# A change to a kernel

A Trainium2 kernel in Tile. Each change is traced through the code before it is run; then its result is given, and at the end why.

## The inputs

From the reference program:

~~~python
D_MODEL = 1024
BATCH = 1
SEQ = 256
DEPTH = 4
GRID_W = 64
CTX_LEN = 256
N_MIXERS = 3
GDN_HEADS = 8
GDN_DK = 128
GDN_DV = 128
GDN_WIDTH = GDN_HEADS * GDN_DK
GDN_CHUNK = 64
SHORT_CONV = 3
SCONV_WIDTH = D_MODEL
DIFF_HEADS = 8
DIFF_DH = D_MODEL // (2 * DIFF_HEADS)
DIFF_DV = 2 * DIFF_DH
DIFF_WIDTH = DIFF_HEADS * DIFF_DV
Q_BLOCK = 128
ROPE_BASE = 10000.0
D_FF = 4 * D_MODEL
N_ADA = 6
EPS = 1e-6
N_A = (DEPTH + 2) // 3
N_B = (DEPTH + 1) // 3
N_C = DEPTH // 3
kernel_name = 'hybrid_gdn_shortconv_diffattn_dit'
F32 = jnp.float32
_drawn_inputs = setup_inputs
def setup_inputs(seed: int = 0) -> dict:
    key = jax.random.key(seed)
    ks = jax.random.split(key, 24)
    D = D_MODEL
    def nrm(k, shape, s):
        return jax.random.normal(k, shape, F32) * s
    gdn_cols = 4 * GDN_WIDTH + 4 * GDN_HEADS
    dt = jnp.exp(jax.random.uniform(ks[13], (N_A, 2, GDN_HEADS), F32, math.log(1e-3), math.log(1e-1)))
    return {
        'x': nrm(ks[0], (BATCH, SEQ, D), 1.0),
        'c': nrm(ks[1], (BATCH, D), 1.0),
        'ctx': nrm(ks[2], (BATCH, CTX_LEN, D), 1.0),
        'c_ctx': nrm(ks[3], (D,), 1.0),
        'norm1_g': 1.0 + nrm(ks[4], (DEPTH, D), 0.02),
        'norm2_g': 1.0 + nrm(ks[5], (DEPTH, D), 0.02),
        'ada_w': nrm(ks[6], (DEPTH, D, N_ADA * D), 0.5 * D ** -0.5),
        'ada_b': nrm(ks[7], (DEPTH, N_ADA * D), 0.02),
        'mlp_w1': nrm(ks[8], (DEPTH, D, D_FF), D ** -0.5),
        'mlp_w2': nrm(ks[9], (DEPTH, D_FF, D), D_FF ** -0.5),
        'gdn_w_in': nrm(ks[10], (N_A, D, gdn_cols), D ** -0.5),
        'gdn_conv': nrm(ks[11], (N_A, SHORT_CONV, 3 * GDN_WIDTH), SHORT_CONV ** -0.5),
        'gdn_a_log': jnp.log(jax.random.uniform(ks[12], (N_A, 2, GDN_HEADS), F32, 1.0, 16.0)),
        'gdn_dt_bias': dt + jnp.log(-jnp.expm1(-dt)),
        'gdn_norm_g': 1.0 + nrm(ks[14], (N_A, GDN_DV), 0.02),
        'gdn_w_out': nrm(ks[15], (N_A, GDN_WIDTH, D), GDN_WIDTH ** -0.5),
        'sconv_w_in': nrm(ks[16], (N_B, D, 3 * SCONV_WIDTH), D ** -0.5),
        'sconv_conv': nrm(ks[17], (N_B, SHORT_CONV, SCONV_WIDTH), SHORT_CONV ** -0.5),
        'sconv_w_out': nrm(ks[18], (N_B, SCONV_WIDTH, D), SCONV_WIDTH ** -0.5),
        'diff_w_in': nrm(ks[19], (N_C, D, 3 * DIFF_WIDTH), D ** -0.5),
        'diff_lambda': nrm(ks[20], (N_C, 4, DIFF_DH), 0.1),
        'diff_norm_g': 1.0 + nrm(ks[21], (N_C, DIFF_DV), 0.02),
        'diff_w_out': nrm(ks[22], (N_C, DIFF_WIDTH, D), DIFF_WIDTH ** -0.5),
        'final_g': 1.0 + nrm(ks[23], (D,), 0.02),
    }
def setup_inputs(seed=0):
    import zlib
    import numpy as np
    out = dict(_drawn_inputs(seed))
    spreads = {}
    factors = {'norm1_g': 3.675,
     'norm2_g': 3.224,
     'gdn_norm_g': 8.0,
     'diff_lambda': 2.877,
     'diff_norm_g': 8.0,
     'final_g': 2.907}
    for name, (base, spread) in spreads.items():
        noise = np.random.default_rng([zlib.crc32(name.encode()), seed]).standard_normal(out[name].shape)
        drawn = base * np.exp(spread * noise) if base else spread * noise
        out[name] = __import__('jax').numpy.asarray(drawn.astype(out[name].dtype))
    for name, factor in factors.items():
        out[name] = (out[name] * factor).astype(out[name].dtype)
    return out
~~~

## The kernel

This version passes the check below. Parts that the changes do not touch are left out, as marked.

~~~python
import math
from collections import deque
from contextlib import ExitStack
import numpy as np
import concourse.bass as bass
import concourse.tile as tile
from concourse import mybir
F32 = mybir.dt.float32
F32R = mybir.dt.float32r
F16 = mybir.dt.float16
BF16 = mybir.dt.bfloat16
U8 = mybir.dt.uint8
# ... lines 13 to 16 left out
P = 128
# ... lines 18 to 20 left out
TT = 2 * T
NB = TT // P
H = 8
# ... lines 24 to 30 left out
LAT = dict(PE=197.0, ACT=150.0, DVE=145.0, POOL=80.0)
# ... lines 32 to 43 left out
class Event:
    def __init__(self, on=False):
        self.on = on
TABLES = {AF.Exp: "natural_log_exp_and_others", AF.Ln: "natural_log_exp_and_others", AF.Silu: "silu_and_others"}
class Issue:
    TABLE = 1283.0
    AHEAD = 50.0
    def __init__(self, nc):
        self.nc = nc
        self.clk = dict(PE=0.0, ACT=0.0, DVE=0.0, POOL=0.0, DMA=0.0)
# ... lines 54 to 60 left out
    def tile(self, pool, tag, shape, dt=F32, bufs=1, hold=False):
        self.n += 1
        t = pool.tile(shape, dt, tag=tag, name=f"{tag}_{self.n}", bufs=bufs)
        ring = self.rings.setdefault((id(pool), tag), deque())
        nm = t.name
        self.birth[nm] = 0.0
        if hold:
            self.held.add(nm)
        if len(ring) >= bufs:
            free = [x for x in ring if x not in self.held]
            if not free:
                raise RuntimeError(f"no free slot for {tag}")
            old = min(free, key=self.idle) if hold else ring[0]
            ring.remove(old)
            self.birth[nm] = self.idle(old)
            self.birth.pop(old, None)
            self.rt.pop(old, None)
            self.ft.pop(old, None)
        ring.append(nm)
        self.rt[nm] = {}
        self.ft[nm] = {}
        return t
# ... lines 83 to 85 left out
    def slot(self, pool, tag, bufs, n=1):
        ring = self.rings.get((id(pool), tag), ())
        n -= bufs - len(ring)
        if n <= 0:
            return 0.0
        idle = sorted(self.idle(x) for x in ring if x not in self.held)
# ... lines 92 to 102 left out
    def check(self, nm):
        if nm not in self.birth:
            raise RuntimeError(f"{nm} is used after its slot was handed on")
# ... lines 106 to 131 left out
    def swap_cost(self, op):
        want = TABLES.get(op.func)
        return self.TABLE if want and want != self.loaded else 0.0
    def do(self, op):
# ... lines 136 to 138 left out
        if self.swap_cost(op):
# ... lines 140 to 165 left out
    def mm(self, out, lhsT, rhs, start, stop, **k):
        n, m = self._n(rhs), self._n(lhsT)
        dt = lhsT.dtype
        if dt == F32R:
            c = n * 0.4167 + 2 if n >= 256 else 215
        elif dt == F32:
            c = n * 1.67 + 5 if n > 64 else 426
        else:
            c = n * 0.4167 + 2
        op = Op("PE", c, [out], [lhsT, rhs], lambda: self.nc.tensor.matmul(out, lhsT=lhsT, rhs=rhs, start=start, stop=stop, **k), LAT["PE"])
        op.pre = m * (0.84 if dt in (F32, F32R) else 0.21)
        if k and k["tile_position"][1]:
            op.cost, op.pre = 20, 0.0
        return op
# ... lines 180 to 183 left out
    def act(self, out, in_, func, bias=0.0, scale=1.0, accum_out=None):
        ptr = [x for x in (bias, scale) if not isinstance(x, float)]
        c = self._n(in_) / 1.2 + (51 if self._ps(in_) else 93) + 93 * len(ptr)
        k = {} if accum_out is None else dict(accum_out=accum_out)
# ... lines 188 to 207 left out
    def vts(self, out, in0, s1, s2, op0, op1=None):
        k = {} if op1 is None else dict(op1=op1)
# ... lines 210 to 232 left out
    def spawn(self, gen, prio):
        self.seq += 1
        e = Strand(prio, self.seq, gen)
        self.tasks.append(e)
        self.step(e)
        return e
    def step(self, e):
        try:
            e.item = next(e.gen)
            e.r = 0.0
        except StopIteration:
            self.tasks.remove(e)
    def due(self, deps):
        t = 0.0
        for d in deps or ():
            if isinstance(d, float):
                v = d
            elif isinstance(d, Event):
                v = 0.0 if d.on else BIG
            elif callable(d):
                v = d()
            else:
                v = self.when(d)
            t = max(t, v)
        return t
    def start(self, e):
        op = e.item
        if not isinstance(op, Op):
            return max(e.r, self.clk["PE"] + self.AHEAD)
        t = self.clk[op.eng]
        if op.alt is not None:
# ... lines 264 to 270 stand in the diff
                if not isinstance(e.item, Op):
                    e.r = self.due(e.item)
                elif e.r >= BIG:
                    e.r = self.ready(e.item)
            while True:
                best = min(self.tasks, key=lambda e: (self.start(e), e.prio, e.seq))
                if best.r >= BIG:
                    raise RuntimeError("strands wait for each other")
                if isinstance(best.item, Op):
                    r = self.ready(best.item)
                    if r > best.r:
                        best.r = r
                        continue
                break
            if isinstance(best.item, Op):
                self.do(best.item)
            self.seq += 1
            best.seq = self.seq
            self.step(best)
# ... lines 290 to 298 stand in the diff
        pool = lambda name, bufs, **k: ctx.enter_context(tc.tile_pool(name=name, bufs=bufs, **k))
        self.cp = pool("cp", 1)
        self.wp = pool("wp", 1)
        self.sp = pool("sp", 1)
        self.psp = pool("psp", 1, space=PSUM)
        self.wlist, self.wt, self.wsplit, self.wraw, self.wdone = [], {}, 0, 0, -1
        self.mods = {}
        self.spare_dve = 0
    def const(self, name, shape, dt=F32):
        return self.I.tile(self.cp, name, shape, dt)
    def mm_slot(self):
        return lambda: self.I.slot(self.psp, "mm", 3)
    def mm_ps(self):
        return self.I.tile(self.psp, "mm", [P, TT], F32, 3, True)
    def ch_slot(self):
# ... lines 314 to 319 stand in the diff
    def pump_raw(self):
        while self.wraw < len(self.wlist) and self.wraw < self.wsplit + self.RAW:
            ap, kc, cols = self.wlist[self.wraw]
            r = self.I.tile(self.wp, "raw", [P, kc, cols], F32, self.RAW)
            self.I.load(r, ap)
            self.wt[self.wraw] = r
            self.wraw += 1
    def splitter(self):
        I = self.I
        for n, (ap, kc, cols) in enumerate(self.wlist):
            self.pump_raw()
            yield [lambda: BIG if n > self.wdone + self.NW else 0.0, self.wt[n],
                   lambda: I.slot(self.wp, "whi", self.NW) - 300.0]
            raw = self.wt[n]
            hi = I.tile(self.wp, "whi", [P, kc, cols], F32R, self.NW)
            lo = I.tile(self.wp, "wlo", [P, kc, cols], F32R, self.NW)
            yield I.acopy(hi, raw)
            if self.spare_dve:
                yield I.ptt(lo, raw, hi.bitcast(F32), ALU.subtract)
            else:
                yield I.vtt(lo, raw, hi.bitcast(F32), ALU.subtract)
            self.wt[n] = (hi, lo)
# ... lines 342 to 349 left out
        I, nc, a = self.I, self.nc, self.a
# ... lines 351 to 360 left out
    def more_consts(self):
        self.begun.on = True
        I, a = self.I, self.a
# ... lines 364 to 368 left out
        self.I.spawn(self.splitter(), 1)
    def views(self):
        I, a = self.I, self.a
# ... lines 372 to 386 left out
        I.do(I.psel(self.ident, self.ident, [[1, P]], ALU.is_equal, 0.0, 0, -1))
        self.ident16 = self.const("ident16", [P, P], F16)
        I.do(I.vcopy(self.ident16, self.ident))
        self.identb = self.const("identb", [P, P], BF16)
        I.do(I.vcopy(self.identb, self.ident))
        self.ones = self.const("ones", [P, P])
        I.do(I.memset(self.ones, 1.0))
        self.eps = self.const("eps", [P, 1])
        I.do(I.memset(self.eps, EPS))
        self.sel = self.const("selb", [96, 16], BF16)
        self.tri, self.mask = [], []
        for d in range(2):
            x = self.const(f"tri{d}", [P, P])
            I.do(I.psel(x, self.ones, [[1 - 2 * d, P]], ALU.is_ge, 0.0, 0, 2 * d - 1))
            self.tri.append(x)
            m = self.const(f"mask{d}", [P, P], BF16)
            I.do(I.vts(m, x, -1.0, 1e30, ALU.add, ALU.mult))
            self.mask.append(m)
        self.lev = self.const("lev", [P, LEVELS, 2, P], U8)
    def ada_all(self):
        yield []
        self.mods[0] = self.I.tile(self.sp, "mod", [P, 48, 2], F32, 2)
# ... lines 409 to 416 stand in the diff
        self.phase = part
        self.ada_prio()
    def ada_rows(self, i, pool, ev):
        I, todo, raws = self.I, deque(range(48)), deque()
        mod = self.mods[i] = I.tile(self.sp, "mod", [P, 48, 2], F32, 2)
        s = I.tile(pool, "adas", [P, 2, D])
        I.load(s, self.a["cvb"])
        def fetch():
            if todo:
                w = I.tile(pool, "adat", [P, D], F32, 4)
                I.load(w, self.a["ada_wT"][i - 1, todo.popleft()])
                raws.append(w)
        for _ in range(3):
            fetch()
        for r in range(2):
            yield I.act(s[:, r, :], s[:, r, :], AF.Silu)
        for m in range(48):
            w = raws.popleft()
            for r in range(2):
                junk = I.tile(pool, "adaj", [P, D], BF16)
                yield I.dot(mod[:, m, r:r + 1], junk, w, s[:, r, :], self.ada_b[:, i, m:m + 1])
# ... lines 438 to 450 stand in the diff
            yield [t]
            yield I.vcopy(out, t)
    def ada(self, i, qs, pool, bufs, first=None):
        I, mod = self.I, self.mods[i]
        raws = deque()
        todo = deque((q, kk) for q in qs for kk in range(2))
        def fetch():
            if todo:
                q, kk = todo.popleft()
                w = I.tile(pool, "adaw", [P, 4, 256], F32, bufs)
                I.load(w, self.a["ada_w"][q, kk])
                raws.append(w)
        for n in range(bufs):
            if n == 4 and first:
                first()
            fetch()
        for q in qs:
            self.ada_q = q
            self.ada_prio()
            yield [raws[0], self.ch_slot()]
            ps = self.ch_ps()
            for kk in range(2):
                w = raws[0]
                if kk:
                    yield [w]
                raws.popleft()
                for j in range(4):
                    I.do(I.mm(ps[32 * j:32 * j + 32, 0:256], self.s32[:, 4 * kk + j, :], w[:, j, :],
                              kk == 0, kk == 1, tile_position=(0, 32 * j)))
                fetch()
            I.spawn(self.ada_fin(i, q, ps), 4)
    def ada_fin(self, i, q, ps):
        I, mod = self.I, self.mods[i]
# ... lines 484 to 487 left out
        yield [rows, self.ch_slot()]
        pt = self.ch_ps()
# ... lines 490 to 497 left out
        self.ada_ev[i][q].on = True
    def gain(self, i, which, A, k):
        c0 = 8 + 24 * which
        yield self.I.stt(A[:, k:k + 2, :], self.mods[i][:, c0 + k:c0 + k + 2, :], 1.0,
                   self.ng[which][:, i, k:k + 2, None].to_broadcast([P, 2, 2]), ALU.add, ALU.mult)
    def rstd(self, out, ps, n):
        yield self.I.act(out, ps, AF.Ln, scale=1.0 / n, bias=self.eps[:, 0:1])
        yield self.I.act(out, out, AF.Exp, scale=-0.5)
    def square_in(self, st, k, half):
        I = self.I
# ... lines 508 to 520 left out
        if st["left"][half] == 0:
            st["ev"][half].on = True
# ... lines 523 to 526 left out
    def norm_state(self):
        return dict(n=[0, 0], left=[NCH, NCH], acc=[None, None], ev=[Event(), Event()])
    def norm_rs(self, st, half):
        I = self.I
        yield [st["ev"][half]]
        yield [st["acc"][half], self.ch_slot()]
        ps = self.ch_ps()
        yield I.mm(ps[:, 0:T], self.ones, st["acc"][half], True, True)
# ... lines 535 to 538 left out
    def norm_strand(self, i, which, st, half, h):
        I = self.I
        yield from self.norm_rs(st, half)
        rs, r, c = st["rs"][half], 1 - half, HALF[half]
        if "A" not in st:
            st["A"] = I.tile(self.sp, f"gain{which}", [P, NCH, 2])
            st["Ak"] = set()
        A = st["A"]
        late = None
        for k in range(NCH):
            q = 12 * which + k // 2
            yield [self.ada_ev[i][q], self.ada_ev[i][q + 4], self.tmp_slot(half)]
            mod = self.mods[i]
            if k // 2 not in st["Ak"]:
                st["Ak"].add(k // 2)
                yield from self.gain(i, which, A, k - k % 2)
            tmp = self.norm_tmp(half)
            yield I.stt(tmp, self.x[k][:, c], A[:, k, r:r + 1], rs, ALU.mult, ALU.mult)
            B = mod[:, 24 * which + k, r:r + 1]
            yield I.act(h[0][k][:, c], tmp, AF.Identity, bias=B)
            if late:
                yield I.stt(*late)
                I.rel(late[1])
            late = (h[1][k][:, c], tmp, B, h[0][k][:, c].bitcast(F32), ALU.add, ALU.subtract)
        yield I.stt(*late)
        I.rel(late[1])
        st["hev"][half].on = True
        if half:
            self.spare_dve -= 1
    def norm_start(self, i, which, st, halves=(0, 1)):
        I = self.I
        h = ([], [])
        for k in range(NCH):
            h[0].append(I.tile(self.sp, f"hh{k}", [P, TT], F32R))
            h[1].append(I.tile(self.sp, f"hl{k}", [P, TT], F32R))
        self.spare_dve += 1
# ... lines 575 to 581 stand in the diff
        yield mm(ps, ah, bl, False, False)
        yield mm(ps, al, bh, False, last)
    def block(self, wn, rhs, kc, cols, ps, s=slice(0, P), m=P, off=0):
        c = slice(cols.start - off, cols.stop - off)
        yield [self.have(wn)]
        wh, wl = self.wt[wn]
        for k in range(kc):
            yield [wh, wl, rhs[0][k][:, c], rhs[1][k][:, c]]
            yield from self.prod(ps[0:m, cols], wh[:, k, s], wl[:, k, s], rhs[0][k][:, c], rhs[1][k][:, c], k == 0, k == kc - 1)
    def joint(self, st, wns, rhs, halves):
        group = []
        for n, wn in enumerate(wns):
            yield [self.mm_slot() if n < 3 else self.ch_slot()]
            group.append((wn, self.mm_ps() if n < 3 else self.ch_ps()))
        for half in halves:
            c = HALF[half]
            for k in range(NCH):
                for wn, ps in group:
                    yield [self.have(wn)]
                    wh, wl = self.wt[wn]
                    m = wh.shape[-1]
                    yield [wh, wl, rhs[0][k][:, c], rhs[1][k][:, c]]
                    yield from self.prod(ps[0:m, c], wh[:, k, :], wl[:, k, :], rhs[0][k][:, c], rhs[1][k][:, c], k == 0, k == NCH - 1)
# ... lines 605 to 609 left out
    def residual(self, i, c0, m, ps, halves, st=None):
        I = self.I
        yield [self.ada_ev[i][(c0 + m) // 2]]
        mod = self.mods[i]
        for half in halves:
# ... lines 615 to 621 left out
    def proj_rounds(self, i, wn, kc, mb, rhs, t0, c0, st, off=0):
        I = self.I
# ... lines 624 to 627 left out
        for q, hs, last in rounds:
            cols = slice(hs[0] * T, (hs[-1] + 1) * T)
            for mm in range(mb):
                yield [self.mm_slot()]
                ps = self.mm_ps()
                yield from self.block(wn[q], rhs, kc, cols, ps, slice(mm * P, mm * P + P), P, off)
                I.spawn(self.residual(i, c0, q * mb + mm, ps, hs, st), 2)
# ... lines 635 to 648 left out
    def mlp(self, i, t0, st, nst, pl):
        I = self.I
# ... lines 651 to 654 left out
        with self.tc.tile_pool(name=f"mlp{i}", bufs=1) as up:
            us = {}
            ada = Event(i + 1 == self.depth)
            if not ada.on:
                I.spawn(self.ada_rows(i + 1, up, ada), 5000)
# ... lines 660 to 672 left out
            for f in range(nf):
                u_tiles(f)
                m0 = 0
                if f == 0:
                    for m, ps in enumerate(pss):
                        I.spawn(u_fin(0, m, ps), 2)
                    m0 = 4
                for m in range(m0, 4):
                    yield [self.mm_slot()]
                    ps = self.mm_ps()
                    yield from self.block(pl[0, f][m], h, NCH, cols, ps)
                    self.done(pl[0, f][m])
                    I.spawn(u_fin(f, m, ps), 2)
# ... lines 686 to 690 left out
            yield [ada]
    def conv_edges(self, u, src, w, halves):
        I = self.I
# ... lines 694 to 705 left out
    def sconv_mixer(self, i, j, st, nst, pl):
        I = self.I
        h = st["h"]
        pss = yield from self.joint(st, [pl[1, 0], pl[2, 0], pl[0, 0], pl[1, 1]], h, (0, 1))
        with self.tc.tile_pool(name=f"sc{i}", bufs=1) as sc:
            yh = [I.tile(sc, f"yh{m}", [P, TT], F32R) for m in range(NCH)]
            yl = [I.tile(sc, f"yl{m}", [P, TT], F32R) for m in range(NCH)]
            r3 = lambda t: t.rearrange("p (a t) -> p a t", a=2)
            def fin(m, pcg, phv, pbg):
                yield [pcg, lambda: I.slot(sc, "cg", 2), lambda: I.slot(sc, "cu", 2)]
                cg = I.tile(sc, "cg", [P, TT], F32, 2, True)
                yield I.acopy(cg, pcg)
                I.rel(pcg)
                z = I.tile(sc, "cz", [P, TT], F32, 2, True)
                u = I.tile(sc, "cu", [P, TT], F32, 2, True)
                yield I.vtt(z, phv, cg, ALU.mult)
                I.rel(phv)
                w = self.sconv[:, m, :]
                yield I.act(u, z, AF.Copy, scale=w[:, 1:2])
                yield from self.conv_edges(r3(u), r3(z), w, (0, 1))
                yield I.vtt(z, pbg, u, ALU.mult)
                I.rel(pbg)
                yield from self.split_into(yh[m], yl[m], z)
                I.rel(cg, z, u)
            for m in range(NCH):
                if m == 0:
                    I.spawn(fin(m, *pss[0:3]), 2)
# ... lines 733 to 740 stand in the diff
                I.spawn(fin(m, *pss), 2)
            self.norm_start(i, 1, nst)
            yield from self.proj_rounds(i, [pl[3, m] for m in range(NCH)], NCH, 1, (yh, yl), 0, 16, nst)
    ORDER = ("k0 k1 g0 g1 k2 k3 g2 r0 k4 g3 g4 k5 k6 g5 r1 k7 g6 r2 g7 r3".split(),
             "k0 k1 g0 k2 g1 g2 g3 k3 k4 g4 r0 g5 g6 k5 k6 k7 r1 g7 r2 r3".split())
    def gdn_plan(self, j):
        w, pl = self.a["gdn_w_in"][j], {}
        for s in self.ORDER[j]:
            n = int(s[1])
            if s[0] == "k":
                pl[s] = [self.plan(w[n, p], NCH, P) for p in range(3)]
                if n == 0:
                    pl["ab"] = self.plan(self.a["gdn_w_ab"][j], NCH, 32)
            elif s[0] == "g":
                pl[s] = self.plan(w[n, 3], NCH, P)
            else:
                pl[s] = [self.plan(self.a["gdn_w_out"][j, n, q], 2, 512) for q in range(2)]
        return pl
    def gdn_mixer(self, i, j, last, st, nst, pl):
        I = self.I
        t0 = T if last else 0
        h = st["h"]
        self.gj, self.gt0 = j, t0
        pss = yield from self.joint(st, pl["k0"] + [pl["ab"]], h, (0, 1))
# ... lines 765 to 774 stand in the diff
            self.ab_ev = Event()
            self.scanned = {(n, d): Event(n < 0) for n in range(-1, H) for d in range(2)}
            allc = slice(0, TT)
            self.spare_dve += 1
            for s in self.ORDER[j]:
                n = int(s[1])
                if s[0] == "k":
                    yield [self.pre_done[n - self.NU]]
                    u = I.tile(gp, "u", [P, 3, TT], F32, self.NU)
                    evs = [Event() for _ in range(3)]
                    if n == 0:
                        I.spawn(self.gates(gp, j, pss.pop()), 1)
                        for p, ps in enumerate(pss):
                            I.spawn(self.conv_fin(n, p, ps, u, evs), 2)
                    else:
                        for p in range(3):
                            c = allc if p < 2 else self.full(t0)
                            yield [self.mm_slot()]
                            ps = self.mm_ps()
                            yield from self.block(pl[s][p], h, NCH, c, ps)
                            self.done(pl[s][p])
                            I.spawn(self.conv_fin(n, p, ps, u, evs), 2)
                    I.spawn(self.head(n, u, evs), 10 + n)
                elif s[0] == "g":
                    yield [self.head_done[n - self.NG], self.mm_slot()]
                    ps = self.mm_ps()
                    yield from self.block(pl[s], h, NCH, self.full(t0), ps)
                    self.done(pl[s])
                    I.spawn(self.gate_fin(n, ps), 2)
                else:
                    self.enter(2 if n == 3 else 1)
                    yield [self.y_ev[2 * n], self.y_ev[2 * n + 1]]
                    if n == 3:
                        self.norm_start(i, 1, nst, (1,) if t0 else (0, 1))
# ... lines 809 to 814 stand in the diff
        w = self.gconv[:, self.gj, part * H + n, :]
        halves = [x for x in range(2) if x * T >= t0]
        yield I.act(u[:, p, t0:], ps[:, t0:], AF.Copy, scale=w[:, 1:2])
        r3 = lambda t: t.rearrange("p (a t) -> p a t", a=2)
        yield from self.conv_edges(r3(u[:, p, :]), r3(ps), w, halves)
        I.rel(ps)
        evs[p].on = True
    def gate_fin(self, n, ps):
        I, t0 = self.I, self.gt0
        g = I.tile(self.gp, "gate", [P, TT - t0], F32, self.NG)
        yield I.acopy(g, ps[:, t0:])
        I.rel(ps)
        self.gate_raw[n] = g
        self.fresh.append(n)
        self.gate_ready[n].on = True
    def silu_gates(self):
        I, t0 = self.I, self.gt0
        while self.fresh:
            n = self.fresh.pop(0)
            g = self.gate_raw[n]
            yield I.act(g, g, AF.Silu)
            self.gate_done[n].on = True
    def gates(self, gp, j, ps):
        I = self.I
        yield [self.scr_slot(3)]
        ys, es, vs = self.scratch(), self.scratch(), self.scratch()
        one = I.tile(gp, "abone", [32, 1])
# ... lines 842 to 847 left out
        yield I.act(e, e, AF.Ln, bias=one)
        yield I.vts(y, y, self.ab_sgn, 0.0, ALU.mult, ALU.max)
        yield I.vtt(y, y, e, ALU.add)
        ea = I.tile(gp, "aba", [32, 1])
        yield I.act(ea, self.ab_par[:, j, 0:1], AF.Exp)
        yield I.vts(y, y, ea, -1.0, ALU.mult, ALU.mult)
        yield [y, self.ch_slot()]
        pt = self.ch_ps()
# ... lines 856 to 861 left out
        yield [vt, self.ch_slot()]
        pg = self.ch_ps()
        for d in range(2):
            yield I.mm(pg[:, d * P:d * P + P], self.tri[d], vf, True, True)
        yield I.mm(pg[:, 2 * P:3 * P], self.ones, vf, True, True)
# ... lines 867 to 871 left out
        for nme in ("ngc", "neg", "bkd", "cd", "beta", "nbeta"):
            r[nme] = I.tile(gp, "ab" + nme, [P, NB, 16])
        g16 = gc[:, :, 0:16]
        yield [gc, self.ch_slot()]
        pr = self.ch_ps()
# ... lines 877 to 888 left out
        g3 = I.tile(gp, "abg3", [96, TT], BF16)
        mid = I.tile(gp, "NT00", [32, TT], BF16)
# ... lines 891 to 901 left out
        self.ab_ev.on = True
    def scratch(self):
        return self.I.tile(self.gp, "scr", [P, TT], F32, self.NSCR, True)
    def scr_slot(self, n=1):
        return lambda: self.I.slot(self.gp, "scr", self.NSCR, n)
    def four(self, ps, lhs, rhs):
        for b in range(NB):
            op = self.I.mm(ps[:, b * P:(b + 1) * P], lhs(b), rhs(b), True, True)
# ... lines 910 to 914 left out
    def pairs(self, ps, lhs, rhs):
        for b in range(NB):
            for x in range(2):
                self.I.do(self.I.mm(ps[:, b * P:(b + 1) * P], lhs[x](b), rhs[x](b), x == 0, x == 1))
        return ps.rearrange("p (b c) -> p b c", b=NB)
    def four_half(self, ps, h, lhs, rhs, w):
        v = ps[:, h * T:(h + 1) * T].rearrange("p (b n w) -> p b n w", b=NB, w=w)
        for b in range(NB):
            self.I.do(self.I.mm(v[:, b], lhs(b), rhs(b), True, True))
        return v
    def head(self, n, u, evs):
        I, gp, t0, j = self.I, self.gp, self.gt0, self.gj
# ... lines 927 to 932 left out
        kq = I.tile(gp, f"kq{s}", [P, 2, TT])
# ... lines 934 to 938 left out
        if t0:
            yield I.memset(kq[:, 1, 0:t0], 0.0)
        yield [u[:, 1, :], self.ch_slot()]
        vt = I.tile(gp, f"vt{s}", [P, NB, P])
        ps = self.ch_ps()
# ... lines 944 to 947 left out
        for x in range(2):
            c = slice(0, TT) if x == 0 else slice(t0, TT)
            sq = sqs[x]
            yield [sq[:, c], self.ch_slot()]
            ps = self.ch_ps()
            yield I.mm(ps[:, c], self.ones, sq[:, c], True, True)
# ... lines 954 to 956 left out
            if x == 0:
                yield I.vtt(kq[:, 0, :], u[:, 0, :], sq, ALU.mult)
            else:
                yield I.stt(kq[:, 1, c], u[:, 2, c], P ** -0.5, sq[:, c], ALU.mult, ALU.mult)
            I.rel(sq)
        self.pre_done[n].on = True
        yield [kq[:, 0, :], self.ch_slot()]
        kt = I.tile(gp, f"kt{s}", [P, NB, P])
        ps = self.ch_ps()
        for b in range(NB):
            yield I.transpose(ps[:, b * P:(b + 1) * P], kq[:, 0, b * P:(b + 1) * P], self.ident)
        yield I.evac(kt, ps.rearrange("p (b c) -> p b c", b=NB))
        I.rel(ps)
        E, EQs = [], []
        for d in range(2):
            r = d * 8 + n
            sel = self.sel[:, r:r + 1].to_broadcast([96, P])
            E.append(I.tile(gp, f"E{s}{d}", [P, NB, P]))
            yield [self.ch_slot(), self.scr_slot()]
            EQ = self.scratch()
            pb = self.ch_ps()
            yield I.mm(pb[:, t0:], sel, ab["g3"][:, t0:], True, True)
            yield I.act(EQ[:, t0:], pb[:, t0:], AF.Exp)
            I.rel(pb)
            yield [self.ch_slot()]
            pe = self.ch_ps()
            yield I.mm(pe, sel, ab["g3"], True, False)
            yield I.mm(pe.rearrange("p (b c) -> p b c", b=NB), self.identb, self.mask[d][:, None, :].to_broadcast([P, NB, P]), False, True)
            for b in range(NB):
                yield I.act(E[d][:, b, :], pe[:, b * P:(b + 1) * P], AF.Exp, bias=ab["ngc"][:, b, r:r + 1])
            I.rel(pe)
# ... lines 988 to 998 stand in the diff
                for b in range(2):
                    yield I.stt(NT[d][:, 2 * bb + b, :], v[:, b, 0, :], ab["nbeta"][:, 2 * bb + b, r:r + 1], E[d][:, 2 * bb + b, :],
                          ALU.mult, ALU.mult)
            for d in range(2):
                if bb * 256 >= t0:
                    yield I.vtt(E[d][:, 2 * bb:2 * bb + 2, :], v[:, :, 1, :], E[d][:, 2 * bb:2 * bb + 2, :], ALU.mult)
            I.rel(ps)
        qd = [I.tile(gp, f"qd{s}", [P, TT]), kq[:, 1, :]]
        for d in range(2):
            yield I.ptt(qd[d][:, t0:], kq[:, 1, t0:], EQs[d][:, t0:], ALU.mult)
            I.rel(EQs[d])
        for d in range(2):
            sg = 1 - 2 * d
            yield I.psel(NT[d], NT[d], [[0, NB], [sg, P]], ALU.is_gt, 0.0, 0, -sg)
        inv = [Event(), Event()]
        for d in range(2):
            I.spawn(self.inverse(n, d, NT[d], inv[d]), prio)
        yield inv
        sh = dict(po=None, left=sum(2 if st else 1 for d in range(2) for st in range(NB)) if not t0 else 8)
        sd = [Event(), Event()]
        for d in range(2):
            I.spawn(self.scan(n, d, kq, kt, vt, E[d], qd[d], NT[d], sh, sd[d]), prio)
# ... lines 1021 to 1025 left out
        yield [sq[:, t0:], self.ch_slot()]
        ps = self.ch_ps()
        yield I.mm(ps[:, t0:], self.ones, sq[:, t0:], True, True)
        yield [ps[:, t0:], self.gate_ready[n], self.round_done[n // 2 - self.NY]]
# ... lines 1030 to 1036 left out
        if n % 2 == 0:
            self.y[n // 2] = tuple([I.tile(gp, f"y{x}{m}", [P, TT - t0], F32R, self.NY) for m in range(2)] for x in range(2))
# ... lines 1039 to 1041 left out
        self.y_ev[n].on = True
        self.head_done[n].on = True
    def inverse(self, n, d, NT, ev):
        I, gp = self.I, self.gp
        s = n % 2
        yield [lambda: I.slot(gp, "Z", self.NZ)]
        Z = I.tile(gp, "Z", [P, 2, NB, P], F16, self.NZ, True)
        W = I.tile(gp, "W", [P, 3, NB, P], F16, self.NZ, True)
# ... lines 1050 to 1057 left out
        def product(lhs, rhs):
            ps = self.ch_ps()
            return ps, (yield from self.four(ps, lhs, rhs))
        yield [Y, self.ch_slot()]
        ps, px = yield from product(at(Y), lambda b: self.ident16)
        yield I.evac(X, px)
        I.rel(ps)
        for l in range(1, LEVELS):
# ... lines 1066 to 1068 left out
            yield [X, N16, self.ch_slot()]
# ... lines 1070 to 1072 left out
            else:
                ps = self.ch_ps()
# ... lines 1075 to 1077 left out
            yield [T1, Y, self.ch_slot()]
            ps = self.ch_ps()
# ... lines 1080 to 1087 left out
        yield [X, Nlo, self.ch_slot(), self.scr_slot()]
        ds = self.scratch()
        res = ds.rearrange("p (b c) -> p b c", b=NB)
        ps = self.ch_ps()
# ... lines 1092 to 1096 left out
        yield [R1, self.ch_slot()]
        ps, px = yield from product(at(Y), at(R1))
# ... lines 1099 to 1101 left out
        yield [dX, self.ch_slot()]
        ps = self.ch_ps()
# ... lines 1104 to 1106 left out
        yield [R2, self.ch_slot()]
        ps = self.ch_ps()
        py = self.pairs(ps, (at(R1), at(R2)), (at(Y), at(Y)))
        yield I.vtt(NT, py, Y, ALU.add)
        I.rel(ps, Z, W)
        ev.on = True
    def scan(self, n, d, kq, kt, vt, A, qd, Y, sh, ev):
        I, gp, t0, ab = self.I, self.gp, self.gt0, self.ab
        s, r = n % 2, d * 8 + n
        small = lambda tag: I.tile(gp, f"{tag}{d}", [P, P])
        S = None
        yield [self.scanned[n - 1, d]]
        def out(lhsT, rhs, blk):
# ... lines 1120 to 1123 left out
            I.do(I.mm(sh["po"][:, blk], lhsT, rhs, sh["first"], sh["left"] == 0))
            sh["first"] = False
        for st, b in enumerate(((0, 1, 2, 3), (1, 0, 3, 2))[d]):
            blk = slice(b * P, (b + 1) * P)
            live = b * P >= t0
            rr = vt[:, b, :]
            if S is not None:
                yield [S, self.ch_slot()]
                p1 = self.ch_ps()
                yield I.mm(p1[:, 0:P], kq[:, 0, blk], S, True, True)
# ... lines 1134 to 1136 left out
                if live:
                    yield [self.po_slot(sh)]
                    out(S, qd[:, blk], blk)
            yield [rr, Y, self.ch_slot()]
            p2 = self.ch_ps()
            yield I.mm(p2[:, 0:P], Y[:, b, :], rr, True, True)
# ... lines 1143 to 1149 left out
            if st < NB - 1:
                yield [vk, self.ch_slot()]
                p3 = self.ch_ps()
                yield I.mm(p3[:, 0:P], kt[:, b, :], vk, True, True)
                S2 = I.tile(gp, f"S{d}", [P, P], F32, 2)
# ... lines 1155 to 1160 left out
            if live:
                yield [vn, self.po_slot(sh)]
                out(vn, A[:, b, :], blk)
        self.scanned[n, d].on = ev.on = True
# ... lines 1165 to 1177 left out
    def diff_mixer(self, i, j, st, nst, pl):
        I = self.I
# ... lines 1180 to 1182 left out
        with self.tc.tile_pool(name=f"df{i}", bufs=1) as dp:
# ... lines 1184 to 1207 left out
            ring = lambda n: {k: Event(k < 0) for k in range(-4, n)}
            self.dh, self.round_done = ring(H), ring(H // 2)
            self.y = {}
            for s in self.DORDER:
                n = int(s[1])
                if s[0] == "h":
                    yield [self.dh[n - self.NQ]]
                    qk = I.tile(dp, "qk", [P, 3, TT], F32, self.NQ)
                    evs = [Event() for _ in range(3)]
                    for x in range(3):
                        if pss:
                            ps = pss.pop(0)
                        else:
                            yield [self.mm_slot()]
                            ps = self.mm_ps()
                            yield from self.block(pl[s][x], h, NCH, slice(0, TT), ps)
                            self.done(pl[s][x])
                        I.spawn(self.qkv_fin(qk, x, ps, evs[x]), 2)
                    I.spawn(self.diff_head(n, qk, evs), 10 + n)
                else:
# ... lines 1228 to 1231 left out
                    self.round_done[n].on = True
    def qkv_fin(self, qk, x, ps, ev):
        yield self.I.evac(qk[:, x, :], ps)
        self.I.rel(ps)
        ev.on = True
    def diff_head(self, n, qk, evs):
        I, dp = self.I, self.dp
        qz = self.qz[n % 2]
        yield list(evs) + [self.dh[n - 2]]
        yield [qk, self.ch_slot()]
        pv = self.ch_ps()
# ... lines 1243 to 1247 left out
        yield [self.ch_slot()]
        pr = self.ch_ps()
        prv = pr.rearrange("p (x t) -> p x t", x=2)
        for x in range(2):
            yield I.mm(prv[:, x, :], self.swap, qk[:, x, T:], True, True)
# ... lines 1253 to 1262 left out
        evs = [[Event() for b in range(2)] for c in range(2)]
        for c in range(2):
            for b in range(2):
                I.spawn(self.diff_probs(n, c, b, qk, qz, aT[c], evs[c][b]), 10 + n)
        po = None
        for c in range(2):
# ... lines 1269 to 1272 left out
            for kb in range(nb):
                yield I.mm(po[:, c * T:(c + 1) * T], v[:, kb, :], aT[c][:, kb, :], kb == 0, kb == nb - 1)
        sq = I.tile(dp, f"sq{n % 2}", [P, TT])
        yield I.act(sq, po, AF.Square)
        yield [sq, self.ch_slot()]
        ps = self.ch_ps()
        yield I.mm(ps, self.ones, sq, True, True)
# ... lines 1280 to 1288 left out
        self.dh[n].on = True
    def diff_probs(self, n, c, b, qk, qz, aT, ev):
        I, dp = self.I, self.dp
# ... lines 1292 to 1297 left out
        for m in range(2):
            yield [qz[:, m, qb], qk[:, 1, 0:nk], self.ch_slot(), lambda: I.slot(dp, "e", self.NE, 2 - m)]
            ps = self.ch_ps()
            e = I.tile(dp, "e", [P, TT], F32, self.NE, True)
            es.append(e)
            yield I.mm(ps[:, 0:nk], qz[:, m, qb], qk[:, 1, 0:nk], True, True)
# ... lines 1304 to 1312 left out
        yield [e0[:, 0:nk], self.ch_slot()]
        pt = self.ch_ps()
        for kb in range(nk // P):
# ... lines 1316 to 1318 left out
        ev.on = True
    def trunk(self):
        I = self.I
# ... lines 1322 to 1325 left out
        self.planned.on = True
        yield [self.begun]
        st = self.norm_state()
        self.norm_start(0, 0, st)
        for half in range(2):
            I.spawn(self.first_squares(st, half), 3)
# ... lines 1332 to 1334 left out
            t0 = T if last else 0
            mixer, mlp = plans[i]
            mst, nst = self.norm_state(), self.norm_state()
            if kind == 0:
                yield from self.gdn_mixer(i, j, last, st, mst, mixer)
            elif kind == 1:
                yield from self.sconv_mixer(i, j, st, mst, mixer)
            else:
                yield from self.diff_mixer(i, j, st, mst, mixer)
            yield from self.mlp(i, t0, mst, nst, mlp)
            st = nst
        yield from self.norm_rs(st, 1)
        for k in range(NCH):
            yield [self.tmp_slot(k % 2)]
            o = self.norm_tmp(k % 2)
            yield I.stt(o, self.x[k][:, T:], self.fg[:, k:k + 1], st["rs"][1], ALU.mult, ALU.mult)
            self.nc.sync.dma_start(out=self.a["out"][:, k, :], in_=o)
            I.rel(o)
    def first_squares(self, st, half):
        for k in range(NCH):
            yield [self.x[k]]
            yield from self.square_in(st, k, half)
# ... lines 1357 to 1363 stand in the diff
            self.ada_task = self.I.spawn(self.ada_all(), 900)
            self.I.run()
def _fm(v):
    v = np.asarray(v)
    n = v.shape[-1] // P
    return np.ascontiguousarray(np.moveaxis(v.reshape(v.shape[:-1] + (n, P)), -1, 0))
PACK = (("ada_b", P, (4, 48)), ("n1g", P, (4, NCH)), ("n2g", P, (4, NCH)), ("fg", P, (NCH,)), ("gconv", P, (2, 24, 3)),
        ("sconv", P, (NCH, 3)), ("gng", P, (2,)), ("dng", P, (1,)), ("ab_par", 32, (2, 2)), ("ab_sgn", 32, (1,)),
        ("sel", 96, (16,)))
PACK_COLS = sum(int(np.prod(s)) for _, _, s in PACK)
def layout(inp):
    f = lambda n: np.asarray(inp[n])
    r = {}
    x = np.concatenate([f("ctx")[0], f("x")[0]], axis=0)
    r["xT"] = np.ascontiguousarray(x.T.reshape(NCH, P, TT).transpose(1, 0, 2))
    cv = np.stack([f("c")[0], f("c_ctx")])
    r["cv"] = np.ascontiguousarray(_fm(cv).transpose(0, 2, 1))
    r["ada_b"] = _fm(f("ada_b"))
    r["n1g"] = _fm(f("norm1_g"))
    r["n2g"] = _fm(f("norm2_g"))
    r["fg"] = _fm(f("final_g"))
    r["gconv"] = np.ascontiguousarray(_fm(f("gdn_conv")).transpose(0, 1, 3, 2))
# ... lines 1386 to 1435 left out
    r["gdn_w_in"] = c(blocks(gw[:, :, :4096], NCH, P)[:, 0].reshape(n, 4, H, P, NCH, P)[:, [1, 2, 0, 3]].transpose(0, 2, 1, 3, 4, 5))
# ... lines 1437 to 1443 left out
    r["diff_w_in"] = blocks(f("diff_w_in"), NCH, P)[:, 0].reshape(-1, 3, H, P, NCH, P)
# ... lines 1445 to 1449 left out
def kernel(**inputs):
# ... lines 1451 to 1454 left out
    a = {n: nc.dram_tensor("in_" + n, v.shape, mybir.dt.from_np(v.dtype), kind="ExternalInput").ap()
         for n, v in arrays.items()}
# ... lines 1457 to 1459 left out
    res = run_bass_kernel_spmd(nc, [{"in_" + n: v for n, v in arrays.items()}], core_ids=[0])
    out = res.results[0]["out_0"]
    return np.ascontiguousarray(out.transpose(1, 0, 2).reshape(D, T).T)[None]
~~~

## The check

Each version is built for the chip and then run in the instruction-level simulator with its race detector on. The run must end, and the outputs must be finite and agree with the reference within bounds. A version can fail by a data race, a semaphore race, a deadlock, NaN or inf, wrong values, a read of memory that it has not written, or a refusal by the build. The simulator fills memory that was never written with NaN and refuses most reads of bytes that still belong to an earlier tile. Tile gives a tile its slot at its first write; tiles of one tag take their slots in the order in which the code first writes them, while other ready work may be reordered; a deadlock over slots is found when the kernel is built.

## Change 1, to the kernel above

~~~diff
--- before.py
+++ after.py
@@ -264,7 +264,7 @@
             t = min(t, self.clk[op.alt.eng])
         if op.eng == "PE":
             t += self.AHEAD
-        return max(e.r, t) + self.swap_cost(op)
+        return max(e.r + self.swap_cost(op), t)
     def run(self):
         while self.tasks:
             for e in self.tasks:
@@ -290,9 +290,7 @@
 class Net:
     NW = 4
     RAW = 3
-    NSCR = 4
-    NU = 2
-    NZ = 3
+    RINGS = (dict(NSCR=4, NU=2, NZ=3, NG=2, NY=1), dict(NSCR=4, NU=2, NZ=4, NG=4, NY=2))
     def __init__(self, tc, ctx, a, depth=4):
         self.tc, self.nc, self.ctx, self.a, self.depth = tc, tc.nc, ctx, a, depth
         self.I = Issue(tc.nc)
@@ -314,6 +312,10 @@
         return lambda: self.I.slot(self.psp, "ch", 4)
     def ch_ps(self):
         return self.I.tile(self.psp, "ch", [P, TT], F32, 4, True)
+    def any_slot(self):
+        return lambda: min(self.mm_slot()(), self.ch_slot()())
+    def any_ps(self):
+        return self.mm_ps() if self.mm_slot()() <= self.ch_slot()() else self.ch_ps()
     def plan(self, ap, kc, cols):
         self.wlist.append((ap, kc, cols))
         return len(self.wlist) - 1
@@ -409,8 +411,9 @@
         with self.tc.tile_pool(name="ada0", bufs=1) as ap:
             yield from self.ada(0, (0, 4, 1, 5, 2, 6, 3, 7), ap, 16, self.more_consts)
         self.opened.on = True
-        yield from self.load_masks()
-        yield from self.ada(0, range(8, 24), self.wp, 2)
+        yield [self.gp_open]
+        yield from self.load_masks(self.gp)
+        yield from self.ada(0, range(8, 24), self.gp, 2)
     def ada_prio(self):
         self.ada_task.prio = 900 if self.phase >= (0 if self.ada_q < 8 else 1 if self.ada_q < 12 else 2) else 5000
     def enter(self, part):
@@ -438,13 +441,13 @@
             fetch()
             self.ada_ev[i][m // 2].on = m % 2 == 1
         ev.on = True
-    def load_masks(self):
+    def load_masks(self, pool):
         I = self.I
         flat = self.lev.rearrange("p l o c -> p (l o c)")
         parts = []
         for x0 in range(0, LEVELS * 2 * P, 1024):
             n = min(1024, LEVELS * 2 * P - x0)
-            t = I.tile(self.wp, "adaw", [P, 1024], F32, 2)
+            t = I.tile(pool, "adaw", [P, 1024], F32, 2)
             I.load(t[:, 0:n], self.a["lev"][:, x0:x0 + n])
             parts.append((flat[:, x0:x0 + n], t[:, 0:n]))
         for out, t in parts:
@@ -575,7 +578,7 @@
         st["hev"] = [Event(), Event()]
         st["h"] = h
         for half in halves:
-            I.spawn(self.norm_strand(i, which, st, half, h), 3)
+            I.spawn(self.norm_strand(i, which, st, half, h), 3 + half)
     def prod(self, ps, ah, al, bh, bl, first, last):
         mm = self.I.mm
         yield mm(ps, ah, bh, first, False)
@@ -733,8 +736,8 @@
                     continue
                 pss = pss[3:] if m == 1 else []
                 for part in (1, 2, 0)[len(pss):]:
-                    yield [self.mm_slot()]
-                    ps = self.mm_ps()
+                    yield [self.any_slot()]
+                    ps = self.any_ps()
                     pss.append(ps)
                     yield from self.block(pl[part, m], h, NCH, slice(0, TT), ps)
                     self.done(pl[part, m])
@@ -765,10 +768,12 @@
         yield [self.opened]
         with self.tc.tile_pool(name=f"gd{i}", bufs=1) as gp:
             self.gp = gp
+            self.gp_open.on = True
             self.gate_raw, self.gate_ready = {}, {n: Event() for n in range(H)}
             self.fresh, self.gate_done = [], {n: Event() for n in range(H)}
-            self.NG, self.NY = (4, 2) if t0 else (2, 1)
-            ring = lambda n: {k: Event(k < 0) for k in range(-4, n)}
+            for k, v in self.RINGS[j].items():
+                setattr(self, k, v)
+            ring = lambda n: {k: Event(k < 0) for k in range(-H, n)}
             self.head_done, self.pre_done, self.round_done = ring(H), ring(H), ring(H // 2)
             self.y_ev = {n: Event() for n in range(H)}
             self.y = {}
@@ -809,6 +814,7 @@
                     yield from self.proj_rounds(i, pl[s], 2, 4, self.y[n], t0, 16, nst if n == 3 else None, t0)
                     self.round_done[n].on = True
             self.spare_dve -= 1
+            yield [] if i else [self.ada_ev[0][23]]
     def conv_fin(self, n, p, ps, u, evs):
         I, t0 = self.I, self.gt0 if p == 2 else 0
         part = (1, 2, 0)[p]
@@ -988,11 +994,12 @@
             EQs.append(EQ)
         NT = [I.tile(gp, f"NT{s}{d}", [P, NB, P]) for d in range(2)]
         for bb in range(2):
-            yield [kq, self.ch_slot()]
+            yield [kq[:, 0, :], kq[:, 1, t0:], self.ch_slot()]
             ps = self.ch_ps()
+            nx = 2 if bb * 256 >= t0 else 1
             for b in range(2):
                 blk = slice((2 * bb + b) * P, (2 * bb + b + 1) * P)
-                yield I.mm(ps[:, b * 256:(b + 1) * 256].rearrange("p (x c) -> p x c", x=2), kq[:, 0, blk], kq[:, :, blk], True, True)
+                yield I.mm(ps[:, b * 256:b * 256 + nx * P].rearrange("p (x c) -> p x c", x=nx), kq[:, 0, blk], kq[:, 0:nx, blk], True, True)
             v = ps.rearrange("p (b x c) -> p b x c", b=2, x=2)
             for d in range(2):
                 r = d * 8 + n
@@ -1357,7 +1364,7 @@
     def run(self):
         with self.tc.manual_schedule():
             self.ada_ev = {i: [Event() for _ in range(24)] for i in range(self.depth)}
-            self.opened, self.begun, self.planned = Event(), Event(), Event()
+            self.opened, self.begun, self.planned, self.gp_open = Event(), Event(), Event(), Event()
             self.consts()
             self.I.spawn(self.trunk(), 1000)
             self.phase = 0
~~~

### Trace

**Step 1. Inventory.**
- `start`: the table swap cost is added to `e.r` only, not to the engine clock.
- Class constants: NSCR, NU and NZ become `RINGS[j]`. j=0 has NZ 3, NG 2, NY 1; j=1 has NZ 4, NG 4, NY 2.
- `any_slot`/`any_ps`: either the PSUM ring "mm" (3) or "ch" (4).
- `ada_all`: waits on `gp_open`; masks and q 8..23 use tag "adaw" in the gdn pool instead of `wp`.
- `load_masks(pool)`: takes the pool as an argument.
- `norm_strand` priority becomes 3 + half.
- sconv: product tiles come from either ring.
- `gdn_mixer`: sets `gp_open`, sets the ring sizes, widens the event ring to -8, and waits on `ada_ev[0][23]` at the end.
- `head`: the second column group of the KK/KQ product is skipped below t0.
- `run`: creates `gp_open`.

**Step 2. `start`.** `return max(e.r + self.swap_cost(op), t)` only orders strands. Does a blocked op slip through? With `e.r` at BIG the sum stays at or above BIG, and `if best.r >= BIG` tests `best.r` itself. `ready` is still evaluated before `do`. Issue order may change, but dependency tracking does not. Events such as `hev` and `ab_ev` remain explicit.

**Step 3. Ring constants.** Who reads NSCR, NU, NZ? The printed readers are `scratch`, `scr_slot`, the "u" tile and `inverse`, all reached after the `setattr` loop. `spawn(self.gates...)` comes later too. j=0 gets exactly the old numbers (4, 2, 3, 2, 1). j=1 keeps NG=4, NY=2, which `(4, 2) if t0` gave before, since layer 3 is the last.
Space: Z is 2·4·128·2 = 2048 B and W is 3·4·128·2 = 3072 B, so layer 3 grows by 5120 B. `wp` loses two "adaw" slots of 4096 B, 8192 B in all, so layer 3 nets −3072 B. Layer 0's pool gains 8192 B and `wp` gives back 8192 B, net 0. No growth anywhere.

**Step 4. NZ=4 and scratch.** Can a fourth inverse starve the "scr" ring? An inverse asks for `self.ch_slot(), self.scr_slot()` in one yield, and no second scratch request is printed while it holds that one. A head collects EQ for d=0 and then d=1. Two heads of different parity need four in total, and whichever reaches its second proceeds and releases. Z's slot guards W as well, because both have NZ buffers and are released together by `I.rel(ps, Z, W)`. NZ does not enter any circular wait.

**Step 5. Event rings.** `range(-H, n)` gives keys -8..7. The lowest index used is `head_done[0 - 4]`, preset on. `round_done[0 - 2]` is also present.

**Step 6. `gp_open` at the start.** Is there a cycle: ada waits for the pool, the pool for the mixer, the mixer for ada? The mixer runs `joint` first, needing h, whose strands need `ada_ev[0][q]` and q+4 with q = k//2, that is 0..7. Those come from the "ada0" pool call, before `self.opened.on = True`. The mixer then passes `[self.opened]`, opens the pool, assigns `self.gp` and sets `gp_open`. `self.gp` is therefore defined when ada resumes. `joint` holds three "mm" tiles and one "ch", leaving three "ch" tiles for ada and the norm sums. No cycle.

**Step 7. Pool lifetime.** Could the gdn pool close under ada? `yield [] if i else [self.ada_ev[0][23]]` parses as a conditional list. For i=0 it waits for the last q's event, set in `ada_fin`, spawned only after q=23's matmuls read the last "adaw" tile. By then `todo` is empty and the masks were copied earlier. `ada_fin` receives no pool. The wait sits inside the `with`. The second read of `self.gp` still sees layer 0's pool for the same reason.

**Step 8. Can `ada_ev[0][23]` be reached?** ada needs "ch" slots and DMA. Priority 5000 only breaks ties. Residual strands for rounds r0..r3 hold "mm" tiles while waiting for events 8..11, but ada uses "ch" (4), of which a head or a scan holds one at a time. Scans need "ch", "po" and prior scans. Progress continues.

**Step 9. Masks.** `self.lev` is read by the inverse (lines left out) and written by the `load_masks` copies, now issued later. Can the read be issued first? The copies go out after DMAs of up to 4 KiB per partition started as the pool opens. The first inverse needs conv edges, gates with several PSUM round trips, norm sums, transposes, the E exponentials and NT: a long dependent chain. The copies have priority 900 and lose only ties on a busy DVE, while this chain leaves DVE idle during its PE and ACT stages. If the order did flip, the read would hit unwritten bytes; whether `ready` blocks on an unwritten tile is in left-out lines. Improbable, not excluded.

**Step 10. Mask staging.** [P,1024] and [P,4,256] F32 are both 4096 B under "adaw" with 2 buffers. If LEVELS·256 gave three or more parts with only two buffers, all loads would precede the copies; that relation is the same as with the earlier tag, whose size was also 4096 B and whose count was also 2, so the new pool adds no pressure. LEVELS itself is not printed.

**Step 11. sconv.** After `yield [self.any_slot()]` the strand is stepped at once, so `any_ps` sees the same state: one ring is below BIG and the smaller is taken. Seven banks exist. With fins m and m+1 holding six and a seventh in the trunk, fins need only "cg"/"cz"/"cu" slots, ACT and DVE, and release on their own. `norm_rs` needs "ch" only after the loop. All tiles are [P,512] F32, one 2 KiB bank, so `ps[0:m, cols]` is legal.

**Step 12. KK/KQ product.** t0=256, bb=0: nx=1, out `ps[:, 0:128]` and `ps[:, 256:384]`, rhs `kq[:, 0:1, blk]`, shapes [P,1,128] on both sides. Readers are `v[:, b, 0, :]`, exactly the written columns. `v[:, :, 1, :]` is guarded by `if bb * 256 >= t0`, false here. For bb=1, nx=2 and everything is written. With t0=0, nx is always 2. The second start=True clears accumulation bits, not data, as the Trainium skill's PSUM page states, and each group is a single matmul. The dependency list covers `kq[:, 1, t0:]`, the part read; the memset of the low part stays.

**Step 13. Norm priority.** It affects ties only. Each half has its own `rs`; the shared gain tile is guarded by `st["Ak"]`. If one half has added an index but its gain op is not yet issued, could the other half read A first? The window is the yielded `gain` op. If half 0 added the index, its op becomes ready on the same mods and wins ties by a smaller number, so in that case the new priority favours the safe order.

**Step 14. Weighing.** No printed line gives a certain fault. The riskiest new access is the gdn-pool "adaw" staging: its end is closed by the wait on `ada_ev[0][23]`, its beginning by `gp_open`. The residual doubt is the later write of `lev`, which would show as a read of unwritten memory. The forecast is a pass.

Verdict before the run: it passes the check (chance of passing: 84 in 100).

### Result

The version passed the check.

## Why change 1 passed

A near version was refused by the build:

~~~text
ValueError: Not enough space for pool "gd3" with 99.5625 kb per partition, max_allocated=0 in MemoryType.SB. There was 99.25 kb per partition left
  Pool allocated at kernel.py:765
  line 1460, in kernel: with tile.TileContext(nc) as tc, ExitStack() as ctx:
~~~

From that version to this one:

~~~diff
--- before.py
+++ after.py
@@ -291,5 +291,5 @@
     NW = 4
     RAW = 3
-    RINGS = (dict(NSCR=4, NU=2, NZ=3, NG=2, NY=1), dict(NSCR=4, NU=2, NZ=4, NG=8, NY=2))
+    RINGS = (dict(NSCR=4, NU=2, NZ=3, NG=2, NY=1), dict(NSCR=4, NU=2, NZ=4, NG=4, NY=2))
     def __init__(self, tc, ctx, a, depth=4):
         self.tc, self.nc, self.ctx, self.a, self.depth = tc, tc.nc, ctx, a, depth
@@ -313,4 +313,8 @@
     def ch_ps(self):
         return self.I.tile(self.psp, "ch", [P, TT], F32, 4, True)
+    def any_slot(self):
+        return lambda: min(self.mm_slot()(), self.ch_slot()())
+    def any_ps(self):
+        return self.mm_ps() if self.mm_slot()() <= self.ch_slot()() else self.ch_ps()
     def plan(self, ap, kc, cols):
         self.wlist.append((ap, kc, cols))
@@ -733,6 +737,6 @@
                 pss = pss[3:] if m == 1 else []
                 for part in (1, 2, 0)[len(pss):]:
-                    yield [self.mm_slot()]
-                    ps = self.mm_ps()
+                    yield [self.any_slot()]
+                    ps = self.any_ps()
                     pss.append(ps)
                     yield from self.block(pl[part, m], h, NCH, slice(0, TT), ps)
@@ -991,9 +995,10 @@
         NT = [I.tile(gp, f"NT{s}{d}", [P, NB, P]) for d in range(2)]
         for bb in range(2):
-            yield [kq, self.ch_slot()]
+            yield [kq[:, 0, :], kq[:, 1, t0:], self.ch_slot()]
             ps = self.ch_ps()
+            nx = 2 if bb * 256 >= t0 else 1
             for b in range(2):
                 blk = slice((2 * bb + b) * P, (2 * bb + b + 1) * P)
-                yield I.mm(ps[:, b * 256:(b + 1) * 256].rearrange("p (x c) -> p x c", x=2), kq[:, 0, blk], kq[:, :, blk], True, True)
+                yield I.mm(ps[:, b * 256:b * 256 + nx * P].rearrange("p (x c) -> p x c", x=nx), kq[:, 0, blk], kq[:, 0:nx, blk], True, True)
             v = ps.rearrange("p (b x c) -> p b x c", b=2, x=2)
             for d in range(2):
~~~

SBUF space for the last layer's pool is where this could most easily have broken. The `RINGS` entry for j=1 keeps `NG=4`. There t0=256, so a "gate" tile `[P, TT - t0]` in F32 takes 256·4 = 1024 B per partition. Four slots take 4 KiB and eight take 8 KiB.

The near version had `NG=8`. Its message gives 99.5625 kb for "gd3" against 99.25 kb left, 0.3125 kb too much. The other differing lines, `any_slot`/`any_ps` and the narrower product, add no SBUF tile. With `NG=4` the pool therefore comes to 95.5625 kb, 3.6875 kb inside that figure (computed, not printed by a run). The rule is in the message: a pool must fit in what the open pools leave.

`NZ=4` costs another 2048 + 3072 = 5120 B for Z and W. Moving "adaw" out of `self.wp` returns 2·4096 = 8192 B, which layer 3 does not spend again, because `ada_all` uses layer 0's pool. Without that move, 91.25 kb would be left for 95.5625 kb (not run). `yield [] if i else [self.ada_ev[0][23]]` keeps layer 0's pool open until the staging tiles have been read.

On a chip. No chip run of this version is shown, and a pass in the simulator leaves that open.

The trace in hindsight. The forecast was right. Step 3 decided the space question: NG unchanged at 4 for j=1, plus 5120 B, minus 8192 B. It never formed the total, so the thin margin of 3.6875 kb went unseen, and step 14 named staging lifetime as the main risk.

Step 3 is false in "The printed readers are `scratch`, `scr_slot`, the "u" tile and `inverse`": `self.pre_done[n - self.NU]` also reads NU, after the `setattr` loop. Step 11 is false in "Seven banks exist": the PSUM page gives 8; seven is 3 + 4 for the rings "mm" and "ch".

Steps 4 and 9 rest partly on left-out lines, and step 10 on the unprinted LEVELS and the earlier code. The pass settles the `lev` order, the mask staging and the gain window of step 13 for the built schedule only.

To carry over. When ring counts grow or staging tiles move between pools, multiply bytes per slot by the count for each pool, layer by layer, and check that the receiving pool stays open until the last staged read.
